# A change to a kernel

A Trainium2 kernel in raw Bass. Each change is traced through the code before it is run; then its result is given, and at the end why.

## The inputs

From the reference program:

~~~python
D_MODEL = 1024
BATCH = 1
SEQ = 512
DEPTH = 2
CTX_LEN = 256
GRID_W = 64
N_MIXERS = 2
N_CONV_LAYERS = (DEPTH + 1) // 2
N_RET_LAYERS = DEPTH // 2
CONV_WIDTH = 31
RET_HEADS = 4
RET_DK = D_MODEL // RET_HEADS
RET_DV = D_MODEL // RET_HEADS
RET_QK = RET_HEADS * RET_DK
RET_V = RET_HEADS * RET_DV
RET_IN = 2 * RET_QK + 3 * RET_V
RET_CHUNK = 128
FFN_DIM = ((8 * D_MODEL // 3 + 127) // 128) * 128
FFN_CONV_WIDTH = 3
ROPE_BASE = 10000.0
NORM_EPS = 1e-6
GN_EPS = 1e-5
kernel_name = "hybrid_conformer_retention_dit"
_drawn_inputs = setup_inputs
def setup_inputs(seed: int = 0) -> dict:
    key = jax.random.key(seed)
    ks = jax.random.split(key, 32)
    f32 = jnp.float32
    d, f = D_MODEL, FFN_DIM
    na, nb = N_CONV_LAYERS, N_RET_LAYERS
    def nrm(k, shape, scale):
        return jax.random.normal(k, shape, f32) * scale
    base_decay = jnp.asarray(np.log(-np.log(1.0 - 2.0 ** (-5.0 - np.arange(RET_HEADS)))), dtype=f32)
    return {
        "x": nrm(ks[0], (BATCH, SEQ, d), 1.0),
        "c": nrm(ks[1], (BATCH, d), 1.0),
        "ctx": nrm(ks[2], (BATCH, CTX_LEN, d), 1.0),
        "c_ctx": nrm(ks[3], (d,), 1.0),
        "ada_w": nrm(ks[4], (DEPTH, d, 6 * d), 0.5 * d ** -0.5),
        "ada_b": nrm(ks[5], (DEPTH, 6 * d), 0.01),
        "norm1_g": 1.0 + nrm(ks[6], (DEPTH, d), 0.02),
        "norm2_g": 1.0 + nrm(ks[7], (DEPTH, d), 0.02),
        "conv_pw1_w": nrm(ks[8], (na, d, 2 * d), d ** -0.5),
        "conv_pw1_b": nrm(ks[9], (na, 2 * d), 0.01),
        "conv_dw_w": nrm(ks[10], (na, CONV_WIDTH, d), CONV_WIDTH ** -0.5),
        "conv_dw_b": nrm(ks[11], (na, d), 0.01),
        "conv_ln_g": 1.0 + nrm(ks[12], (na, d), 0.02),
        "conv_ln_b": nrm(ks[13], (na, d), 0.01),
        "conv_pw2_w": nrm(ks[14], (na, d, d), d ** -0.5),
        "conv_pw2_b": nrm(ks[15], (na, d), 0.01),
        "ret_w_in": nrm(ks[16], (nb, d, RET_IN), d ** -0.5),
        "ret_w_out": nrm(ks[17], (nb, RET_V, d), RET_V ** -0.5),
        "ret_decay_f": base_decay[None, :] + nrm(ks[18], (nb, RET_HEADS), 0.01),
        "ret_decay_b": base_decay[None, :] + nrm(ks[19], (nb, RET_HEADS), 0.01),
        "ret_gn_f": 1.0 + nrm(ks[20], (nb, RET_V), 0.02),
        "ret_gn_b": 1.0 + nrm(ks[21], (nb, RET_V), 0.02),
        "ffn_w_in": nrm(ks[22], (DEPTH, d, 2 * f), d ** -0.5),
        "ffn_dw_w": nrm(ks[23], (DEPTH, FFN_CONV_WIDTH, f), FFN_CONV_WIDTH ** -0.5),
        "ffn_dw_b": nrm(ks[24], (DEPTH, f), 0.01),
        "ffn_w_out": nrm(ks[25], (DEPTH, f, d), f ** -0.5),
        "final_g": 1.0 + nrm(ks[26], (d,), 0.02),
    }
def setup_inputs(seed=0):
    import zlib
    import numpy as np
    out = dict(_drawn_inputs(seed))
    spreads = {}
    factors = {'ada_b': 2.978,
     'norm1_g': 5.068,
     'norm2_g': 6.264,
     'conv_pw1_b': 8.0,
     'conv_dw_b': 8.0,
     'conv_ln_g': 8.0,
     'conv_ln_b': 8.0,
     'conv_pw2_b': 8.0,
     'ret_gn_f': 8.0,
     'ret_gn_b': 8.0,
     'ffn_dw_b': 8.0,
     'final_g': 2.792}
    for name, (base, spread) in spreads.items():
        noise = np.random.default_rng([zlib.crc32(name.encode()), seed]).standard_normal(out[name].shape)
        drawn = base * np.exp(spread * noise) if base else spread * noise
        out[name] = __import__('jax').numpy.asarray(drawn.astype(out[name].dtype))
    for name, factor in factors.items():
        out[name] = (out[name] * factor).astype(out[name].dtype)
    return out
~~~

## The kernel

This version passes the check below. Parts that the changes do not touch are left out, as marked.

~~~python
from contextlib import ExitStack
import concourse.bass as bass
from concourse import mybir
F32 = mybir.dt.float32
F32R = mybir.dt.float32r
ALU = mybir.AluOpType
ACT = mybir.ActivationFunctionType
ds = bass.ds
P = 128
D = 1024
KT = D // P
LAT, CTX = 512, 256
TOK = LAT + CTX
LT, CT = LAT // P, CTX // P
PART = CTX
DEPTH = 2
F = ((8 * D // 3 + 127) // 128) * 128
FT = F // P
# ... lines 19 to 42 left out
PARTS_BEFORE = [sum(NORM_PARTS[:n]) for n in range(7)]
FULL = KT // 2
# ... lines 45 to 52 stand in the diff
S_FFN = FT + KT * (len(CHUNKS) - 1)
S_RET = S_FFN0 + S_FFN + tail_uses(3)
# ... lines 55 to 65 left out
def sq_count(norm, u, t=None):
    if u < FULL and t is None:
        return SQ_BEFORE[norm] + u + 1
    at = 0 if norm == 2 and u < FULL else (3 * FULL if norm == 2 else FULL)
# ... lines 70 to 76 left out
ADA_B = 0
NORM1, NORM2 = 96, 112
PW1_B, DW_B, LN_G, LN_B, PW2_B, FFN_DW_B, FINAL_G, C_COL = 128, 144, 152, 160, 168, 176, 220, 228
# ... lines 80 to 86 stand in the diff
PRODS = ODD_TAPS + ACT_EVEN
DVE_STEPS = DVE_EVEN + EVEN_TAPS
LEAD = EVEN_TAPS - DVE_EVEN
PROD_RING = 4
LAST_ODD = 5
# ... lines 92 to 100 stand in the diff
        def sem(name):
            return stack.enter_context(nc.semaphore(name))
        with ExitStack() as same:
            X_rounded = sb("X_rounded", [P, KT, TOK], F32R, same)
        X = sb("X", [P, KT, TOK])
# ... lines 106 to 114 left out
        tmp = sb("tmp", [P, 2, TOK])
        par = sb("par", [P, 768])
        ident = sb("ident", [P, P])
        mean_of = sb("mean_of", [P, P])
        eps = sb("eps", [P, 2])
        silu_c = sb("silu_c", [P, KT, 32])
        mod = sb("mod", [P, DEPTH, 48, 2])
        gain = sb("gain", [P, DEPTH, 2, KT, 2])
# ... lines 123 to 127 left out
        rrow = sb("rrow", [P, 2, ROWS])
        rcol = sb("rcol", [P, 2, GRID_W])
# ... lines 130 to 136 stand in the diff
            ada = sb("ada", [P, 2, KT // 2, GROUP * P], F32, ph)
            with ExitStack() as start:
                ada_more = sb("ada_more", [P, 2, KT // 2, GROUP * P], F32, start)
                ada_half = sb("ada_half", [P, KT // 2, GROUP * P], F32, start)
# ... lines 141 to 146 left out
            sum_w = sb("sum_w", [P, EVEN_TAPS * KT], F32, ph)
# ... lines 148 to 192 left out
        ada_first = [[ada[:, 0], ada[:, 1]], [ada_more[:, 0], ada_more[:, 1]], [ada_half[:], ada_tail],
                     [ada[:, 0], ada[:, 1]]]
        norm_buf = [tmp[:, 0], tmp[:, 1], sq[:, 0], sq[:, 1]]
# ... lines 196 to 210 left out
        def score_hi(d, at):
            if at >= 8:
                return rot_rounded[:, (2 * d + at - 8) * P:(2 * d + at - 7) * P]
# ... lines 214 to 225 stand in the diff
        def diagonal(n):
            return conv[:, KT - 1, n * P:(n + 1) * P] if n < 6 else ada_row0[:, (n - 6) * P:(n - 5) * P]
        def odd_weight(j, b):
            col = DW_W + KT * (2 * j + 1) + b
            return par[:, col:col + 1]
        def sum_weight(j, b):
            return sum_w[:, KT * j + b:KT * j + b + 1]
        raw_ready = [sem(f"raw_ready{r}") for r in range(RING)]
        first_raw = [sem("first_raw0"), sem("first_raw1")]
        hi_ready = sem("hi_ready")
# ... lines 236 to 254 stand in the diff
        ada_row_ready = sem("ada_row_ready")
# ... lines 256 to 264 stand in the diff
        rows_ready = sem("rows_ready")
        xn_ready = sem("xn_ready")
# ... lines 267 to 277 left out
        sum_w_ready = sem("sum_w_ready")
# ... lines 279 to 340 left out
        def part(t):
            return slice(t * PART, (t + 1) * PART)
        def groups(both):
            return [(0, LATS), (1, CTXS)] if both else [(0, LATS)]
        def stat_bank(norm, t):
            bank = (1, 5, 1)[t] if norm < 2 else 6 + (PARTS_BEFORE[norm] + t) % 2
            return ps[:, bank, 0:PART]
        def modulation_of(norm, t):
            return (0 if norm < 3 else 1), (0 if norm in (0, 3) else 1), t // 2
# ... lines 350 to 355 stand in the diff
            return 4 * FT * layer
        OUT_PS = [[0, 1], [3, 4]]
        def out_cols(half):
            return slice(half * LAT, (half + 1) * LAT)
# ... lines 360 to 369 left out
        def squared(t, j):
            return prod[:, j % 4, 0:PART] if t and j >= 4 else norm_buf[j % 4][:, part(t)]
        def xn(j, cols=slice(0, TOK)):
# ... lines 373 to 407 stand in the diff
                sp.dma_start(dst, src).then_inc(consts_in, 16)
            def load(unit, r, src):
                if not (isinstance(unit, int) and unit < RING):
                    sp.wait_ge(lo_ready, unit - (RING - 1))
# ... lines 412 to 434 left out
            def load_conv(unit):
# ... lines 436 to 438 left out
                else:
                    col = (unit - 2 * KT) * P
                    load(unit, unit % RING, pw2_w[0][:, col:col + P])
            def load_group(m):
# ... lines 443 to 451 stand in the diff
            load_group(4)
            for b in range(KT + 2):
# ... lines 454 to 466 left out
            def store(t, c, half):
                tok = (2 * t + c) * P
                sp.dma_start(out[0][tok:tok + P, out_cols(half)], otok[:, 2 * t + c, out_cols(half)]).then_inc(stored, 16)
            for n in range(4):
                sp.wait_ge(out_by_act, n + 1)
                store(0, n % 2, n // 2)
            for half in range(2):
                sp.wait_ge(out_by_act, 4 + half + 1)
                store(1, 0, half)
                sp.wait_ge(out_by_dve, half + 1)
                store(1, 1, half)
            sp.wait_ge(stored, 16 * KT)
        @block.gpsimd
        def _(pool):
            nc.gpsimd.memset(mean_of[:], 1.0 / D).then_inc(filled, 1)
# ... lines 482 to 488 stand in the diff
                               pw1_w[0][:, col:col + P].rearrange("(k p) n -> p k n", p=P)).then_inc(first_raw[unit], 16)
# ... lines 490 to 499 stand in the diff
            def add_products(b, ns):
                p = b % 2
                for n in ns:
                    at = add_at(b, n)
                    pool.wait_ge(prod_ready, PRODS * b + n + 1)
                    if at:
                        pool.wait_ge(prod_added, at)
# ... lines 507 to 509 left out
                    nc.gpsimd.tensor_tensor(row, row, prod[:, at % PROD_RING, 0:w], ALU.add).then_inc(prod_added, 1)
            def finish_rows(b):
# ... lines 512 to 520 left out
                pool.wait_ge(slot_read[1], S_PW1 // 2 + b + 1)
# ... lines 522 to 553 left out
        def _(pe):
            def mm(o, a, b, first, last):
                return nc.tensor.matmul(o, a, b, start=first, stop=last, skip_group_check=True)
            def slot_free(s, half):
                p = s % 2
                if half is None:
                    half = s // 2
                if not (isinstance(half, int) and half < 1):
                    pe.wait_ge(slot_read[p], half)
# ... lines 563 to 577 left out
            def slot(p, bank):
                return ps[:, 3 * p + bank, :]
# ... lines 580 to 664 left out
            def token_sums(t, tiles):
                bank = 6 + (PARTS_BEFORE[5] + t) % 2
# ... lines 667 to 703 left out
                for c in range(2):
                    out_piece(1, c, 1)
# ... lines 706 to 712 stand in the diff
                    else:
                        pe.wait_ge(ada_in[half], 16 * m - 48)
                    w = ada_first[m][half] if first else ada[:, half]
                    for k in range(KT // 2):
                        o = mm(ps[32 * k:32 * k + 32, 6, :], silu_c[:, half * (KT // 2) + k, :], w[:, k, :],
                               half == 0, half == 1)
                    o.then_inc(ada_done, 1)
            def ada_transposes(m):
                pe.wait_ge(ada_row_ready, m + 1)
                if not isinstance(m, int) or m:
                    pe.wait_ge(mod_sum, m)
# ... lines 724 to 782 stand in the diff
                for q in range(2):
                    b = 2 * i + q
                    if isinstance(i, int) and b == 0:
                        continue
                    for h in range(2):
                        if h == 0:
                            pe.wait_ge(sig_ready, b)
                        else:
                            pe.wait_ge(slot_read[0], b + S_PW1 // 2)
# ... lines 792 to 934 left out
            for h in range(HEADS):
# ... lines 936 to 976 left out
                for d in range(2):
# ... lines 978 to 984 left out
                    for i in range(LT):
                        o = ps[:, 3 + i // 2, (i % 2) * DH:(i % 2 + 1) * DH]
                        js = range(0, i + 1) if d == 0 else range(i, LT)
                        for n, j in enumerate(js):
                            at = sum((LT - a) if d == 0 else (a + 1) for a in range(j)) + (i - j if d == 0 else i)
# ... lines 990 to 1002 left out
        def _(act):
            A = nc.scalar.activation
            def split_hi(unit, r):
                if isinstance(unit, int):
                    if unit >= UNITS:
                        return
                    if unit < 2:
                        act.wait_ge(first_raw[unit], 16)
                    else:
                        act.wait_ge(raw_ready[r], 16 * raw_loads(unit))
                    if unit >= RING:
                        act.wait_ge(unit_done, unit - (RING - 1))
                A(w_hi[:, r, :], w_raw[:, r, :], ACT.Copy).then_inc(hi_ready, 1)
# ... lines 1016 to 1022 left out
            def bank(p, b):
                return ps[:, 3 * p + b, :]
            def square(norm, u, w, t=None):
                cols = slice(0, w) if t is None else part(t)
# ... lines 1027 to 1032 left out
            def root(norm, t):
                act.wait_ge(sq_summed, PARTS_BEFORE[norm] + t + 1)
                A(rstd[:, part(t)], stat_bank(norm, t), ACT.Sqrt, bias=eps[:, 0:1]).then_inc(std_ready, 1)
            def norm_hi(norm, t, tiles):
                n_at = KT * (PARTS_BEFORE[norm] + t)
                def hi(j):
                    b = norm_buf[j % 4][:, part(t)]
                    if norm == 1:
                        act.wait_ge(modulated, KT * t + j + 1)
                        A(H_hi[:, j, part(t)], b, ACT.Copy).then_inc(h_hi_ready, 1)
                    else:
                        A(H_hi[:, j, part(t)], b, ACT.Identity, bias=shift(norm, t, j)).then_inc(h_hi_ready, 1)
# ... lines 1045 to 1056 left out
            def ada_copy(m):
                act.wait_ge(ada_done, 2 * m + 2)
# ... lines 1059 to 1099 stand in the diff
                for n in ns:
                    odd = n >= ACT_EVEN
                    j = n - ACT_EVEN if odd else DVE_EVEN + n
                    col = DW_W + KT * (2 * j + (1 if odd else 0)) + b
# ... lines 1104 to 1107 left out
                    else:
                        at = add_at(b, n)
                        dst = prod[:, at % PROD_RING, 0:HALF if odd else HALF + 1]
                        if at >= PROD_RING:
                            act.wait_ge(prod_added, at - PROD_RING + 1)
# ... lines 1113 to 1117 left out
            def gates(b):
                act.wait_ge(unit_done, 2 * b + 1)
                if b:
                    act.wait_ge(slot_read[0], S_PW1 // 2 + b)
                bias = par[:, PW1_B + KT + b:PW1_B + KT + b + 1]
                A(rstd[:, LATS], bank(0, 1), ACT.Sigmoid, bias=bias)
                A(rstd[:, CTXS], ps[:, 5, 0:CTX], ACT.Sigmoid, bias=bias).then_inc(sig_ready, 1)
# ... lines 1125 to 1175 left out
            def gated_part(p, b, t, gates, bias=None):
                A(tmp[:, p, part(t)], bank(p, b)[:, 0:PART], ACT.Identity, scale=gates[t // 2],
                  bias=0.0 if bias is None else bias[t // 2]).then_inc(slot_read[p], 1)
# ... lines 1179 to 1247 left out
            def last_out_phase(blk, s, x_at):
# ... lines 1249 to 1277 left out
                        act.wait_ge(x_updated, x_at + e + 1)
                        square(5, u, None, t)
# ... lines 1280 to 1286 stand in the diff
                if t < 2:
                    norm_hi(1, t + 1, LN_TILES[i])
                if (t, i) in ((0, 3), (1, 2)):
                    ada_copy(22 + t)
# ... lines 1291 to 1293 left out
            def ffn(blk, s, layer, both, x_at):
                f = 0
                for c_no, n in enumerate(CHUNKS):
                    act.wait_ge(x_updated, x_at)
                    def pairs(i):
# ... lines 1299 to 1402 left out
        def _(dve):
            v = nc.vector
            def bank(p, b):
                return ps[:, 3 * p + b, :]
            def split_lo(unit, r):
                if isinstance(unit, int) and unit >= UNITS:
                    return
                dve.wait_ge(hi_ready, unit + 1)
                v.tensor_tensor(w_lo[:, r, :], w_raw[:, r, :], w_hi[:, r, :].bitcast(F32), ALU.subtract) \
                    .then_inc(lo_ready, 1)
# ... lines 1413 to 1417 left out
            def add_squares(norm, u, w, t=None):
                cols = slice(0, w) if t is None else part(t)
# ... lines 1420 to 1451 left out
            def two(ap):
                return ap.unsqueeze(2).to_broadcast([P, ap.shape[1], 2])
            def ada_sum(m, layer, g):
                dve.wait_ge(ada_T, m + 1)
                v.tensor_reduce(mod[:, layer, GROUP * g:GROUP * (g + 1), :],
                                ps[:, 7, :].rearrange("p (t j c) -> p t c j", j=4, c=32)[:, :, 0:2, :],
                                mybir.AxisListType.X, ALU.add).then_inc(mod_sum, 1)
            def modulation(m, layer, t0, t1, at):
                dve.wait_ge(mod_sum, m + 1)
                v.tensor_tensor(mod[:, layer, t0:t1, :], mod[:, layer, t0:t1, :],
                                two(par[:, ADA_B + 48 * layer + t0:ADA_B + 48 * layer + t1]), ALU.add) \
                    .then_inc(mod_ready, 1)
                at += 1
                dve.wait_ge(mod_ready, at)
                for sub, (col, g) in enumerate(((8, NORM1), (32, NORM2))):
                    if t0 <= col < t1:
# ... lines 1468 to 1490 stand in the diff
                dve.wait_ge(h0_hi_ready, j + 1)
                v.tensor_tensor(H_lo[:, j, :], norm_buf[j % 4], H_hi[:, j, :].bitcast(F32), ALU.subtract) \
                    .then_inc(h0_lo_ready, 1)
            def first_tiles(js):
                first_shifted(js[0])
                for a, j in enumerate(js):
# ... lines 1497 to 1519 stand in the diff
            dve.wait_ge(eye_in, 16)
            for t in range(6):
# ... lines 1522 to 1555 stand in the diff
            for b in upad:
                for lo, hi in ((0, PAD // 2), (PAD // 2 + LAT // 2, CTX_PAD // 2), (CTX_PAD // 2 + CTX // 2, PHASE + 1)):
                    o = v.memset(b.rearrange("p (f m) -> p f m", f=2)[:, :, lo:hi], 0.0)
            o.then_inc(padded, 1)
            pairs = par[:, DW_W:DW_W + 2 * ODD_TAPS * KT].rearrange("p (j f b) -> p j f b", f=2, b=KT)
            v.tensor_tensor(sum_w[:, 0:ODD_TAPS * KT].rearrange("p (j b) -> p j b", b=KT), pairs[:, :, 0, :], pairs[:, :, 1, :],
                            ALU.add).then_inc(sum_w_ready, 1)
            v.tensor_scalar(sum_w[:, ODD_TAPS * KT:], par[:, DW_B:DW_B + KT], 2.0, None, ALU.mult).then_inc(sum_w_ready, 1)
            def sum_done(b, j):
                return (DVE_STEPS - 2) * b + (j + 1 if j < LEAD else 2 * j + 1 - LEAD)
            def even_done(b, j):
                return (DVE_STEPS - 2) * b + 2 * j + LEAD + 2
            def sum_tap(b, j):
                frm = both_phases[:, j:j + HALF]
                if j < ODD_TAPS:
# ... lines 1571 to 1575 left out
                if j == 0:
                    v.tensor_scalar(sum_acc, frm, w, sum_w[:, ODD_TAPS * KT + b:ODD_TAPS * KT + b + 1],
                                    ALU.mult, ALU.add).then_inc(tap_done, 1)
                elif j < EVEN_TAPS - 1:
                    v.scalar_tensor_tensor(sum_acc, frm, w, sum_acc, ALU.mult, ALU.add).then_inc(tap_done, 1)
                else:
                    if b >= 2:
                        dve.wait_ge(conv_ready, b - 1)
                    v.scalar_tensor_tensor(tap_sum[:, b % 2, :], frm, w, sum_acc, ALU.mult, ALU.add)                         .then_inc(slot_read[1], 1)
                    dve.wait_ge(slot_read[1], S_PW1 // 2 + b + 1)
# ... lines 1586 to 1600 left out
            def taps(b, js):
# ... lines 1602 to 1605 left out
            def last_block(b):
                made = (DVE_STEPS - 2) * b
                at = {}
# ... lines 1609 to 1655 left out
            for b in range(KT):
# ... lines 1657 to 1661 left out
                bias = par[:, PW1_B + b:PW1_B + b + 1]
# ... lines 1663 to 1690 left out
            def last_rows(b):
# ... lines 1692 to 1694 left out
                v.tensor_tensor(tap_sum[:, p, :], tap_sum[:, p, :], sum_part, ALU.add).then_inc(last_row, 1)
                dve.wait_ge(prod_added, (PRODS - 2) * KT - LAST_ODD)
                v.tensor_tensor(row, row, odd_part, ALU.add).then_inc(last_row, 1)
                dve.wait_ge(last_row, 2)
                v.tensor_tensor(conv_rows(b)[:, 0, :], even[:, 0:HALF], row, ALU.add).then_inc(last_row, 1)
                dve.wait_ge(last_row, 3)
                v.tensor_tensor(row, row, even[:, 1:HALF + 1], ALU.add).then_inc(last_row, 1)
# ... lines 1702 to 1708 stand in the diff
                for j in range(KT):
                    last = j == KT - 1
                    mean = bank(0, 0)[:, part(t)]
# ... lines 1712 to 1833 left out
            def ln_after(t, i):
                if t < 2:
                    norm_lo(1, t + 1, LN_TILES[i])
                if (t, i) == (0, 2):
                    dve.wait_ge(slot_read[1], S_LN // 2 + 1)
                    dve.wait_ge(ctx_centered, POOL_CENTERS)
                    for j in range(POOL_CENTERS, KT):
                        v.tensor_tensor(conv_part(j, 2), conv_part(j, 2), rstd[:, part(2)], ALU.subtract) \
                            .then_inc(ctx_centered, 1)
# ... lines 1843 to 1851 stand in the diff
            normed(2, 2)
            def ffn(blk, s, layer, both, x_at):
# ... lines 1854 to 1856 left out
                for c_no, n in enumerate(CHUNKS):
                    def pairs(i):
                        for q in range(2):
# ... lines 1860 to 1865 left out
                            dve.wait_ge(g_first, 2 * i + (layer * FT + f + q + 1))
                            streams = [(bank(q, 1), 0, LAT)] + ([(bank(q, 2)[:, CTX:], LAT, CTX)] if both else [])
                            for b, t0, m in streams:
                                v.scalar_tensor_tensor(t[:, t0 + 1:t0 + m], b[:, 0:m - 1], wt[0], t[:, t0 + 1:t0 + m],
                                                       ALU.mult, ALU.add).then_inc(g_taps, 1)
                            for n_s, (b, t0, m) in enumerate(streams):
                                dve.wait_ge(g_taps, 2 * steps * i + (t_at + n_s + 1))
                                v.scalar_tensor_tensor(t[:, t0:t0 + m - 1], b[:, 1:m], wt[1], t[:, t0:t0 + m - 1],
                                                       ALU.mult, ALU.add).then_inc(g_taps, 1)
                            dve.wait_ge(g_silu, 2 * i + (layer * FT + f + q + 1))
# ... lines 1876 to 1929 left out
            for h in range(HEADS):
# ... lines 1931 to 2005 left out
                for d in range(2):
# ... lines 2007 to 2042 left out
                    else:
                        v.tensor_tensor(dst, dst, gate, ALU.mult).then_inc(y_step, 1)
                        dve.wait_ge(y_step, 3 * h + 2)
                        v.tensor_tensor(y_tok, y_tok, dst, ALU.add).then_inc(y_step, 1)
# ... lines 2047 to 2055 stand in the diff
    p = np.arange(P)
    half = DH // 4
    freqs = (10000.0 ** (-np.arange(half, dtype=f) / f(half))).astype(f)
    sign = np.where(p < half, -1.0, 1.0)[:, None]
    def table(pos):
        ang = (pos[None, :].astype(f) * freqs[p % half][:, None]).astype(f).astype(np.float64)
        return np.stack([np.cos(ang), sign * np.sin(ang)], axis=1).astype(f)
    col = np.stack([p, p + LAT - P, CTX - 1 - p, CTX - 1 - P - p, p, p + P], axis=1).astype(f)
    return {
        "eye": np.eye(P, dtype=f),
        "ages": np.broadcast_to(np.arange(LAT, dtype=f), (P, LAT)).copy(),
        "tri_low": (p[None, :] <= p[:, None]).astype(f),
        "tri_up": (p[None, :] >= p[:, None]).astype(f),
        "rope_row": table(np.arange(ROWS)),
        "rope_col": table(np.arange(GRID_W)),
        "token_cols": col,
    }
def kernel(**inputs):
    import numpy as _np
    import concourse.bacc as _bacc
    from concourse import mybir as _mybir
# ... lines 2077 to 2083 stand in the diff
    backbone(nc, *args)
    r = _run(nc, [arrays], core_ids=[0])
    return r.results[0]["out"]
~~~

## The check

Each version is built for the chip and then run in the instruction-level simulator with its race detector on. The run must end, and the outputs must be finite and agree with the reference within bounds. A version can fail by a data race, a semaphore race, a deadlock, NaN or inf, wrong values, a read of memory that it has not written, or a refusal by the build. The simulator fills memory that was never written with NaN and refuses most reads of bytes that still belong to an earlier tile. The race detector takes semaphore waits and drains, with what follows from them, as order. Queue order serves between TensorE's matmuls and transposes, except in the row-tile case below; on another engine it does not order a compute instruction's write after an earlier compute instruction's read, whatever the distance. It also counts as data races, when nothing orders them, two engines on one PSUM bank and 32-partition quadrant, reads included; two matmuls from different row tiles of one tiling mode into one bank and quadrant; and two Pool instructions in which different Q7 cores both read or both write the same 16 partitions, the cores being counted from each operand's start partition. A wait on an engine's compute instruction covers its earlier compute instructions. Most reads of SBUF or PSUM bytes last written under another tensor's name are refused, padding included.

## Change 1, to the kernel above

~~~diff
--- before.py
+++ after.py
@@ -45,8 +45,7 @@
 OUT_BANK = [0, 1, 2, 3]
 def tail_uses(parts):
     return FULL + (KT - FULL) * parts
-S_XT = 0
-S_PW1 = S_XT + 12
+S_PW1 = 0
 S_LN = S_PW1 + 2 * KT
 S_PW2 = S_LN + 2
 S_FFN0 = S_PW2 + 3 * KT
@@ -80,7 +79,7 @@
 DW_W = 256
 FFN_DW_W = 512
 GROUP = 4
-FIRST_GROUPS = [0, 2, 1, 3]
+FIRST_GROUPS = 4
 EVEN_TAPS, ODD_TAPS = (TAPS + 1) // 2, TAPS // 2
 DVE_EVEN = 14
 ACT_EVEN = EVEN_TAPS - DVE_EVEN
@@ -92,9 +91,8 @@
 LAST_SUM = 5
 POOL_SQUARES = 5
 POOL_CENTERS = 2
-def backbone(nc, x, c, ctx_tok, c_ctx, ada_w, ada_b, norm1_g, norm2_g, pw1_w, pw1_b, dw_w, dw_b, ln_g, ln_b,
-             pw2_w, pw2_b, ret_w_in, ret_w_out, decay_f, decay_b, gn_f, gn_b, ffn_w_in, ffn_dw_w, ffn_dw_b,
-             ffn_w_out, final_g, eye, ages, tri_low, tri_up, rope_row, rope_col, token_cols, out):
+def backbone(nc, x_cols, params, ada_groups, pw1_w, pw2_w, ret_w_in, ret_w_out, decay_f, decay_b, gn_f, gn_b,
+             ffn_w_in, ffn_w_out, eye, ages, tri_low, tri_up, rope_row, rope_col, token_cols, out):
     with ExitStack() as stack:
         def sb(name, shape, dt=F32, where=stack):
             return where.enter_context(nc.sbuf_tensor(name, shape, dt))
@@ -130,7 +128,6 @@
         tcol = sb("tcol", [P, 6])
         zeta = sb("zeta", [P, HEADS, 2, CT])
         tok_st = sb("tok_st", [P, 6, 2, 6])
-        tok_mv = sb("tok_mv", [P, 6, 2])
         tok_rstd = sb("tok_rstd", [P, 6])
         with ExitStack() as ph:
             conv = sb("conv", [P, KT, OUTW], F32, ph)
@@ -214,12 +211,11 @@
             if d == 0:
                 return k_rounded[:, at // 2, at % 2 * P:(at % 2 + 1) * P]
             return decay_rounded[:, at // 4, at % 4 * P:(at % 4 + 1) * P]
-        xin = conv[:, :, :].rearrange("p a b -> p (a b)")[:, 0:6 * D].rearrange("p (t d) -> p t d", t=6)
-        prow = tmp[:, :, :].rearrange("p a b -> p (a b)")[:, 0:768].rearrange("p (a b) -> p a b", b=P)
         otok = w_raw[:]
         out_rstd = tok_rstd[:, 0:LT]
         tok_std_row = tok_st[:, 0, 0, 0:1]
         ps = stack.enter_context(nc.psum_tensor("ps", [P, 8, 512], F32))
+        tok_sums = ps[:, 5, 0:6]
         rstd_rows = ps[:, 3:5, :].rearrange("p a b -> p (a b)")[:, 0:TOK]
         sum_acc, even_acc = ps[:, 3, 0:HALF], ps[:, 4, 0:HALF + 1]
         sum_part, odd_part = ps[:, 1, 0:HALF], ps[:, 5, 0:HALF]
@@ -236,19 +232,16 @@
         lo_ready = sem("lo_ready")
         unit_done = sem("unit_done")
         slot_read = [sem("slot_read0"), sem("slot_read1")]
-        par_rows = sem("par_rows")
-        tap_rows = sem("tap_rows")
+        par_in = sem("par_in")
         consts_in = sem("consts_in")
         eye_in = sem("eye_in")
         ages_in = sem("ages_in")
-        tokens_in = [sem("tokens_in0"), sem("tokens_in1"), sem("tokens_in2")]
+        x_in = [sem(f"x_in{n}") for n in range(KT // 2)]
         ada_first_in = [sem(f"ada_first_in{g}") for g in range(4)]
         part_done = sem("part_done")
         stat_sq = sem("stat_sq")
         stat_used = sem("stat_used")
         filled = sem("filled")
-        par_T = sem("par_T")
-        par_ready = sem("par_ready")
         silu_c_ready = sem("silu_c_ready")
         ada_in = [sem("ada_in0"), sem("ada_in1")]
         ada_done = sem("ada_done")
@@ -256,9 +249,8 @@
         ada_T = sem("ada_T")
         mod_sum = sem("mod_sum")
         mod_ready = sem("mod_ready")
-        xT_done = sem("xT_done")
-        tok_stats = sem("tok_stats")
-        tok_var = sem("tok_var")
+        x_squared = sem("x_squared")
+        x_summed = sem("x_summed")
         tok_std = sem("tok_std")
         tok_rstd_ready = sem("tok_rstd_ready")
         diag_ready = sem("diag_ready")
@@ -350,6 +342,8 @@
         def shift(norm, t, j):
             layer, half, m = modulation_of(norm, t)
             return mod[:, layer, 24 * half + j, m:m + 1]
+        def first_shift(j):
+            return 4 * (j // 2) + j % 2
         def conv_part(j, t):
             return conv[:, j, t * PART:(t + 1) * PART] if t < 2 else conv[:, j, CTX_OUT:OUTW]
         def taps_at(layer):
@@ -373,35 +367,16 @@
             return conv[:, j, cols]
         block = stack.enter_context(nc.Block())
         def load_first(eng, m, half):
-            rows = slice(half * D // 2, (half + 1) * D // 2)
-            g = FIRST_GROUPS[m]
-            eng.dma_start(ada_first[m][half], ada_w[0][rows, g * GROUP * P:(g + 1) * GROUP * P]
-                          .rearrange("(k p) n -> p k n", p=P)).then_inc(ada_first_in[m], 16)
+            eng.dma_start(ada_first[m][half], ada_groups[m, half].rearrange("p (k n) -> p k n", n=GROUP * P)) \
+                .then_inc(ada_first_in[m], 16)
         def raw_loads(unit):
             return unit // RING + (0 if unit % RING < 2 else 1)
         @block.sync
         def _(sp):
-            for n, (lo, rows, src) in enumerate([
-                    (C_COL, 8, c.rearrange("b (t p) -> (b t) p", p=P)),
-                    (C_COL + 8, 8, c_ctx.rearrange("(t p) -> t p", p=P)),
-                    (0, 96, ada_b.rearrange("l (t p) -> (l t) p", p=P)),
-                    (NORM1, 16, norm1_g.rearrange("l (t p) -> (l t) p", p=P)),
-                    (NORM2, 16, norm2_g.rearrange("l (t p) -> (l t) p", p=P)),
-                    (PW1_B, 16, pw1_b.rearrange("l (t p) -> (l t) p", p=P)),
-                    (DW_B, 8, dw_b.rearrange("l (t p) -> (l t) p", p=P)),
-                    (LN_G, 8, ln_g.rearrange("l (t p) -> (l t) p", p=P)),
-                    (LN_B, 8, ln_b.rearrange("l (t p) -> (l t) p", p=P)),
-                    (PW2_B, 8, pw2_b.rearrange("l (t p) -> (l t) p", p=P)),
-                    (FFN_DW_B, 44, ffn_dw_b.rearrange("l (t p) -> (l t) p", p=P)),
-                    (FINAL_G, 8, final_g.rearrange("(t p) -> t p", p=P)),
-                    (DW_W, 128, dw_w[0].rearrange("k (t p) -> (k t) p", p=P)[0:128]),
-                    (DW_W + 128, 120, dw_w[0].rearrange("k (t p) -> (k t) p", p=P)[128:248]),
-                    (FFN_DW_W, 66, ffn_dw_w[0].rearrange("k (t p) -> (k t) p", p=P)),
-                    (FFN_DW_W + 128, 66, ffn_dw_w[1].rearrange("k (t p) -> (k t) p", p=P))]):
-                r0 = lo % P
-                sp.dma_start(prow[r0:r0 + rows, lo // P, :], src).then_inc(par_rows if lo < DW_W else tap_rows, 16)
-                if n == 0:
-                    sp.dma_start(ident[:], eye).then_inc(eye_in, 16)
+            sp.dma_start(par[:], params).then_inc(par_in, 16)
+            for n in range(KT // 2):
+                sp.dma_start(X[:, 2 * n:2 * n + 2, :], x_cols[:, 2 * n:2 * n + 2, :]).then_inc(x_in[n], 16)
+            sp.dma_start(ident[:], eye).then_inc(eye_in, 16)
             for dst, src in ((rrow[:], rope_row), (rcol[:], rope_col), (tcol[:], token_cols),
                              (decay_log[:, 0:HEADS], decay_f.to_broadcast([P, HEADS])),
                              (decay_log[:, HEADS:], decay_b.to_broadcast([P, HEADS]))):
@@ -443,9 +418,8 @@
                 layer, g = (m % 2, m // 2 - 2 + (4 if m % 2 == 0 else 0)) if m < 20 else (1, m - 12)
                 for half in range(2):
                     sp.wait_ge(ada_done, 2 * m - 1 + half)
-                    rows = slice(half * D // 2, (half + 1) * D // 2)
-                    sp.dma_start(ada[:, half], ada_w[layer][rows, g * GROUP * P:(g + 1) * GROUP * P]
-                                 .rearrange("(k p) n -> p k n", p=P)).then_inc(ada_in[half], 16)
+                    sp.dma_start(ada[:, half], ada_groups[12 * layer + g, half]
+                                 .rearrange("p (k n) -> p k n", n=GROUP * P)).then_inc(ada_in[half], 16)
             sp.wait_ge(ada_done, 6)
             load_conv(2)
             load_conv(3)
@@ -482,7 +456,7 @@
             nc.gpsimd.memset(eps[:, 0:1], NORM_EPS).then_inc(filled, 1)
             nc.gpsimd.memset(eps[:, 1:2], GN_EPS).then_inc(filled, 1)
             nc.gpsimd.memset(silu_c[:], 0.0).then_inc(filled, 1)
-            pool.wait_ge(tokens_in[0], 32)
+            pool.wait_ge(x_in[1], 16)
             def load_gate_or_value(unit):
                 col = (1 - unit) * D
                 pool.dma_start(w_raw[:, unit, :].rearrange("p (k n) -> p k n", n=P),
@@ -490,10 +464,9 @@
             for m in range(2):
                 for half in range(2):
                     load_first(pool, m, half)
-            load_gate_or_value(0)
+                load_gate_or_value(m)
             for half in range(2):
                 load_first(pool, 2, half)
-            load_gate_or_value(1)
             for half in range(2):
                 pool.wait_ge(ada_done, 1 + half)
                 load_first(pool, 3, half)
@@ -706,7 +679,7 @@
             def ada_products(m):
                 if not isinstance(m, int) or m:
                     pe.wait_ge(ada_row_ready, m)
-                first = isinstance(m, int) and m < 4
+                first = isinstance(m, int) and m < FIRST_GROUPS
                 for half in range(2):
                     if first:
                         pe.wait_ge(ada_first_in[m], 32)
@@ -724,59 +697,39 @@
                 for t in range(GROUP):
                     o = nc.tensor.transpose(ps[:, 7, t * P:(t + 1) * P], ada_row(m)[:, t * P:(t + 1) * P], ident[:])
                 o.then_inc(ada_T, 1)
-            def token_transposes(t):
-                pe.wait_ge(tokens_in[t], 32)
-                for jj in range(KT // 2):
-                    s = S_XT + 4 * t + jj
-                    slot_free(s, None)
-                    for a in range(2):
-                        for tt in range(2):
-                            m = nc.tensor.transpose(slot(s % 2, 0)[:, a * PART + tt * P:a * PART + (tt + 1) * P],
-                                                    xin[:, 2 * t + tt, (2 * jj + a) * P:(2 * jj + a + 1) * P], ident[:])
-                    m.then_inc(xT_done, 1)
-            pe.wait_ge(eye_in, 16)
-            token_transposes(0)
-            token_transposes(1)
-            def par_transposes(blocks, bank):
-                for n, (j, rows) in enumerate(blocks):
-                    m = nc.tensor.transpose(ps[:, bank, n * P:n * P + rows], prow[0:rows, j, :], ident[0:rows, 0:rows])
-                m.then_inc(par_T, 1)
-            pe.wait_ge(par_rows, 16 * 12)
-            par_transposes([(0, 128), (1, 116)], 6)
-            token_transposes(2)
-            pe.wait_ge(silu_c_ready, 2)
-            pe.wait_ge(par_ready, 1)
-            ada_products(0)
-            pe.wait_ge(tap_rows, 16 * 4)
-            par_transposes([(2, 128), (3, 120), (4, 66), (5, 66)], 1)
-            ada_transposes(0)
-            pe.wait_ge(filled, 4)
+            pe.wait_ge(filled, 1)
+            for k in range(KT):
+                pe.wait_ge(x_squared, k + 1)
+                for t in range(6):
+                    m = mm(tok_sums[:, t:t + 1], norm_buf[k % 4][:, t * P:(t + 1) * P], mean_of[:, 0:1],
+                           k == 0 and t == 0, k == KT - 1)
+                m.then_inc(x_summed, 1)
             pe.wait_ge(diag_ready, 1)
-            pe.wait_ge(slot_read[1], S_PW1 // 2)
             mm(ps[:, 3, :], mean_of[:], flat_sq[:, LATS], True, True)
             mm(ps[:, 4, 0:CTX], mean_of[:], flat_sq[:, CTXS], True, True).then_inc(rows_ready, 1)
-            ada_products(1)
-            ada_transposes(1)
+            pe.wait_ge(silu_c_ready, 2)
+            pe.wait_ge(eye_in, 16)
+            ada_products(0)
+            ada_transposes(0)
             def first_block(h, k0, k1):
                 streams = [(slot(0, 1 - h), LATS), (ps[:, 2 if h else 5, 0:CTX], CTXS)]
                 unit_product(h, h, KT, (H_hi, H_lo), streams, (h0_lo_ready, 0), unit_done if k1 == KT else None, k0, k1,
                              value_lat_done if h and k1 == KT else None)
-            for p in range(2):
-                pe.wait_ge(slot_read[p], S_PW1 // 2)
-            first_block(0, 0, 1)
+            first_block(0, 0, 2)
+            ada_products(1)
+            ada_transposes(1)
+            first_block(1, 0, 2)
+            first_block(0, 2, 4)
             ada_products(2)
-            first_block(0, 1, 3)
             ada_transposes(2)
-            first_block(0, 3, 4)
-            pe.wait_ge(par_ready, 2)
+            first_block(1, 2, 4)
+            first_block(0, 4, 6)
             ada_products(3)
-            first_block(1, 0, 1)
             ada_transposes(3)
-            first_block(1, 1, 4)
-            first_block(0, KT // 2, KT - 2)
+            first_block(1, 4, 6)
             ada_products(4)
-            first_block(0, KT - 2, KT)
-            first_block(1, KT // 2, KT)
+            first_block(0, 6, KT)
+            first_block(1, 6, KT)
             ada_transposes(4)
             ada_products(5)
             def pw1_body(i):
@@ -1059,41 +1012,32 @@
                 if not isinstance(m, int) or m:
                     act.wait_ge(ada_T, m)
                 A(ada_row(m), ps[:, 6, :], ACT.Copy).then_inc(ada_row_ready, 1)
-            for t in range(LT):
-                act.dma_start(xin[:, t, :], x[0, t * P:(t + 1) * P, :]).then_inc(tokens_in[t // 2], 16)
-            for t in range(CT):
-                act.dma_start(xin[:, LT + t, :], ctx_tok[0, t * P:(t + 1) * P, :]).then_inc(tokens_in[2], 16)
             act.wait_ge(filled, 4)
-            for s in range(S_PW1):
-                t, jj = s // 4, s % 4
-                if s == 8:
-                    act.wait_ge(par_ready, 1)
-                    for v in range(2):
-                        A(silu_c[:, :, v], par[:, C_COL + 8 * v:C_COL + 8 * v + 8], ACT.Silu).then_inc(silu_c_ready, 1)
-                act.wait_ge(xT_done, s + 1)
-                A(X[:, 2 * jj:2 * jj + 2, part(t)], bank(s % 2, 0).rearrange("p (a n) -> p a n", a=2), ACT.Copy) \
-                    .then_inc(slot_read[s % 2], 1)
-            act.wait_ge(tok_var, 2)
-            A(tok_rstd[:], tok_mv[:, :, 1], ACT.Sqrt, bias=eps[:, 0:1]).then_inc(tok_std, 1)
-            ada_copy(0)
-            ada_copy(1)
-            split_hi(0, 0)
+            act.wait_ge(par_in, 16)
+            for v in range(2):
+                A(silu_c[:, :, v], par[:, C_COL + 8 * v:C_COL + 8 * v + 8], ACT.Silu).then_inc(silu_c_ready, 1)
+            for k in range(KT):
+                act.wait_ge(x_in[k // 2], 16)
+                if k >= 4:
+                    act.wait_ge(x_summed, k - 3)
+                A(norm_buf[k % 4], X[:, k, :], ACT.Square).then_inc(x_squared, 1)
+            act.wait_ge(x_summed, KT)
+            A(tok_rstd[:], tok_sums, ACT.Sqrt, bias=eps[:, 0:1]).then_inc(tok_std, 1)
             def first_hi(j):
-                act.wait_ge(mod_ready, 2 if j < KT // 2 else 4)
+                act.wait_ge(mod_ready, 2 * (j // 2) + 2)
                 act.wait_ge(xn_ready, j + 1)
                 for m, toks in groups(True):
                     a = A(H_hi[:, j, toks], xn(j, toks), ACT.Identity, scale=gain[:, 0, 0, j, m:m + 1],
-                          bias=mod[:, 0, j, m:m + 1])
+                          bias=mod[:, 0, first_shift(j), m:m + 1])
                 a.then_inc(h0_hi_ready, 1)
-            for j in range(KT // 2):
-                first_hi(j)
-            split_hi(1, 1)
-            ada_copy(2)
-            ada_copy(3)
-            for j in range(KT // 2, KT):
-                first_hi(j)
-                if j in (4, 6):
-                    split_hi(j // 2, j // 2)
+            for m in range(FIRST_GROUPS):
+                ada_copy(m)
+                if m < 2:
+                    split_hi(m, m)
+                for j in (2 * m, 2 * m + 1):
+                    first_hi(j)
+            split_hi(2, 2)
+            split_hi(3, 3)
             ada_copy(4)
             act.wait_ge(h0_lo_ready, KT)
             def products(b, ns):
@@ -1280,7 +1224,7 @@
                 token_root(1)
                 for half in range(2):
                     out_row(1, 0, half)
-            act.wait_ge(mod_ready, 7)
+            act.wait_ge(mod_ready, 11)
             def ln_steps(t, i):
                 if (t, i) == (1, 0):
                     root(1, 2)
@@ -1468,23 +1412,23 @@
                         v.scalar_tensor_tensor(gain[:, layer, sub], mod[:, layer, col:col + KT, :], 1.0,
                                                two(par[:, g + KT * layer:g + KT * (layer + 1)]), ALU.add, ALU.mult) \
                             .then_inc(mod_ready, 1)
-            def first_modulation(m, half):
-                dve.wait_ge(mod_sum, m)
-                js = slice(half * GROUP, (half + 1) * GROUP)
+            def first_modulation(m):
+                dve.wait_ge(mod_sum, m + 1)
+                js = slice(2 * m, 2 * m + 2)
                 rows = par[:, ADA_B:ADA_B + 2 * KT].rearrange("p (a j) -> p a j", a=2)[:, :, js]
-                cols = mod[:, 0, 0:2 * KT, :].rearrange("p (a j) c -> p a j c", a=2)[:, :, js, :]
-                v.tensor_tensor(cols, cols, rows.unsqueeze(3).to_broadcast([P, 2, GROUP, 2]), ALU.add).then_inc(mod_ready, 1)
-                dve.wait_ge(mod_ready, 2 * half + 1)
-                v.scalar_tensor_tensor(gain[:, 0, 0, js, :], mod[:, 0, KT + half * GROUP:KT + (half + 1) * GROUP, :], 1.0,
-                                       two(par[:, NORM1 + half * GROUP:NORM1 + (half + 1) * GROUP]), ALU.add, ALU.mult) \
+                cols = mod[:, 0, 4 * m:4 * m + 4, :].rearrange("p (a j) c -> p a j c", a=2)
+                v.tensor_tensor(cols, cols, rows.unsqueeze(3).to_broadcast([P, 2, 2, 2]), ALU.add).then_inc(mod_ready, 1)
+                dve.wait_ge(mod_ready, 2 * m + 1)
+                v.scalar_tensor_tensor(gain[:, 0, 0, js, :], mod[:, 0, 4 * m + 2:4 * m + 4, :], 1.0,
+                                       two(par[:, NORM1 + 2 * m:NORM1 + 2 * m + 2]), ALU.add, ALU.mult) \
                     .then_inc(mod_ready, 1)
-                dve.wait_ge(mod_ready, 2 * half + 2)
+                dve.wait_ge(mod_ready, 2 * m + 2)
             def first_shifted(j):
                 if j >= 4:
                     dve.wait_ge(h0_lo_ready, j - 3)
                 for m, toks in groups(True):
                     o = v.tensor_scalar(norm_buf[j % 4][:, toks], xn(j, toks), gain[:, 0, 0, j, m:m + 1],
-                                        mod[:, 0, j, m:m + 1], ALU.mult, ALU.add)
+                                        mod[:, 0, first_shift(j), m:m + 1], ALU.mult, ALU.add)
                 o.then_inc(h0_shifted, 1)
             def first_lo(j):
                 dve.wait_ge(h0_shifted, j + 1)
@@ -1497,23 +1441,7 @@
                     if a + 1 < len(js):
                         first_shifted(js[a + 1])
                     first_lo(j)
-            for t in range(6):
-                if t % 2 == 0:
-                    dve.wait_ge(tokens_in[t // 2], 32)
-                if t == 4:
-                    dve.wait_ge(par_T, 1)
-                    v.tensor_copy(par[:, 0:244], ps[:, 6, 0:244]).then_inc(par_ready, 1)
-                for half in range(2):
-                    o = v.bn_stats(tok_st[:, t, half, :], xin[:, t, half * 512:(half + 1) * 512])
-            o.then_inc(tok_stats, 1)
-            dve.wait_ge(tok_stats, 1)
-            for t in range(6):
-                o = v.bn_aggr(tok_mv[:, t, :], tok_st[:, t, :, :])
-            o.then_inc(tok_stats, 1)
-            dve.wait_ge(tok_stats, 2)
-            v.tensor_tensor(tok_rstd[:], tok_mv[:, :, 0], tok_mv[:, :, 0], ALU.mult).then_inc(tok_var, 1)
-            dve.wait_ge(tok_var, 1)
-            v.tensor_tensor(tok_mv[:, :, 1], tok_mv[:, :, 1], tok_rstd[:], ALU.add).then_inc(tok_var, 1)
+            dve.wait_ge(par_in, 16)
             dve.wait_ge(tok_std, 1)
             v.reciprocal(tok_rstd[:], tok_rstd[:]).then_inc(tok_rstd_ready, 1)
             dve.wait_ge(tok_rstd_ready, 1)
@@ -1522,34 +1450,22 @@
                 o = v.tensor_scalar(flat_sq[:, t * P:(t + 1) * P], ident[:], tok_rstd[:, t:t + 1], float(D),
                                     ALU.mult, ALU.mult)
             o.then_inc(diag_ready, 1)
-            dve.wait_ge(par_T, 2)
-            v.tensor_copy(par[:, 256:504], ps[:, 1, 0:248])
-            for layer in range(DEPTH):
-                o = v.tensor_copy(par[:, FFN_DW_W + P * layer:FFN_DW_W + P * layer + 66],
-                                  ps[:, 1, 256 + P * layer:256 + P * layer + 66])
-            o.then_inc(par_ready, 1)
-            ada_sum(0, 0, FIRST_GROUPS[0])
-            for p in range(2):
-                dve.wait_ge(slot_read[p], S_PW1 // 2)
             dve.wait_ge(rows_ready, 1)
             def normed_rows(js):
                 for j in js:
                     v.tensor_tensor(xn(j), X[:, j, :], rstd_rows, ALU.mult).then_inc(xn_ready, 1)
                 dve.wait_ge(xn_ready, js[-1] + 1)
-            normed_rows(range(KT // 2))
-            dve.wait_ge(par_ready, 2)
-            ada_sum(1, 0, FIRST_GROUPS[1])
-            first_modulation(2, 0)
-            first_shifted(0)
-            split_lo(0, 0)
-            first_lo(0)
-            first_tiles(range(1, KT // 2))
-            split_lo(1, 1)
-            normed_rows(range(KT // 2, KT))
-            ada_sum(2, 0, FIRST_GROUPS[2])
-            ada_sum(3, 0, FIRST_GROUPS[3])
-            first_modulation(4, 1)
-            first_tiles(range(KT // 2, KT))
+            normed_rows(range(KT))
+            for m in range(FIRST_GROUPS):
+                ada_sum(m, 0, m)
+                first_modulation(m)
+                if m < 2:
+                    first_shifted(2 * m)
+                    split_lo(m, m)
+                    first_lo(2 * m)
+                    first_tiles([2 * m + 1])
+                else:
+                    first_tiles([2 * m, 2 * m + 1])
             split_lo(2, 2)
             split_lo(3, 3)
             dve.wait_ge(h0_lo_ready, KT)
@@ -1702,7 +1618,7 @@
                 dve.wait_ge(last_row, 4)
                 v.tensor_tensor(conv_rows(b)[:, 1, :], tap_sum[:, p, :], row, ALU.subtract).then_inc(conv_ready, 1)
             last_rows(KT - 1)
-            modulation(18, 0, 16, 48, 4)
+            modulation(18, 0, 16, 48, 8)
             v.tensor_tensor(pw2_gb[:], mod[:, 0, 16:24, :], two(par[:, PW2_B:PW2_B + KT]), ALU.mult) \
                 .then_inc(mod_ready, 1)
             def center(t):
@@ -1843,9 +1759,9 @@
                 if (t, i) in ((0, 3), (1, 1), (2, 1)):
                     ada_sum(21 + t, 1, 9 + t)
                 if (t, i) == (2, 1):
-                    modulation(23, 1, 0, 48, 7)
+                    modulation(23, 1, 0, 48, 11)
             by_parts(2 * PW2, 0, S_PW2, 0, 0, 3, 2, ln_before, ln_after)
-            dve.wait_ge(mod_ready, 10)
+            dve.wait_ge(mod_ready, 14)
             by_parts(2 * PW2 + FULL, FULL, S_PW2, 0, 3 * FULL, 3, 2, tail_before(2), tail_after(2))
             split_lo(2 * PW2 + 11, 3)
             recip(2, 2)
@@ -2047,9 +1963,29 @@
             y_parts(HEADS - 1)
             out_phase_norm(RET_OUT, S_RET_OUT, X_RET_OUT, False, 4)
             ffn(FFN1, S_FFN1, 1, False, X_FFN1)
-_INS = ["x", "c", "ctx", "c_ctx", "ada_w", "ada_b", "norm1_g", "norm2_g", "conv_pw1_w", "conv_pw1_b", "conv_dw_w",
-        "conv_dw_b", "conv_ln_g", "conv_ln_b", "conv_pw2_w", "conv_pw2_b", "ret_w_in", "ret_w_out", "ret_decay_f",
-        "ret_decay_b", "ret_gn_f", "ret_gn_b", "ffn_w_in", "ffn_dw_w", "ffn_dw_b", "ffn_w_out", "final_g"]
+_PLAIN = ["conv_pw1_w", "conv_pw2_w", "ret_w_in", "ret_w_out", "ret_decay_f", "ret_decay_b", "ret_gn_f", "ret_gn_b",
+          "ffn_w_in", "ffn_w_out"]
+def laid_out(inputs):
+    import numpy as np
+    def columns(name):
+        return np.asarray(inputs[name]).reshape(-1, P).T
+    params = np.zeros((P, 768), np.float32)
+    for at, name in ((ADA_B, "ada_b"), (NORM1, "norm1_g"), (NORM2, "norm2_g"), (PW1_B, "conv_pw1_b"), (DW_B, "conv_dw_b"),
+                     (LN_G, "conv_ln_g"), (LN_B, "conv_ln_b"), (PW2_B, "conv_pw2_b"), (FFN_DW_B, "ffn_dw_b"),
+                     (FINAL_G, "final_g"), (C_COL, "c"), (C_COL + KT, "c_ctx"), (DW_W, "conv_dw_w")):
+        rows = columns(name)
+        params[:, at:at + rows.shape[1]] = rows
+    taps = columns("ffn_dw_w").reshape(P, DEPTH, 3 * FT)
+    for layer in range(DEPTH):
+        params[:, FFN_DW_W + P * layer:FFN_DW_W + P * layer + 3 * FT] = taps[:, layer]
+    tokens = np.concatenate([np.asarray(inputs["x"])[0], np.asarray(inputs["ctx"])[0]])
+    x_cols = np.ascontiguousarray(tokens.reshape(TOK, KT, P).transpose(2, 1, 0))
+    w = np.asarray(inputs["ada_w"])
+    first = w[0][:, 0:2 * D].reshape(D, 2, FIRST_GROUPS, 2 * P).transpose(0, 2, 1, 3).reshape(D, 2 * D)
+    both = np.concatenate([first, w[0][:, 2 * D:], w[1]], axis=1)
+    groups = np.ascontiguousarray(both.reshape(2, KT // 2, P, 24, GROUP * P).transpose(3, 0, 2, 1, 4)
+                                  .reshape(24, 2, P, KT // 2 * GROUP * P))
+    return [("x_cols", x_cols), ("params", params), ("ada_groups", groups)]
 def shape_constants():
     import numpy as np
     f = np.float32
@@ -2077,7 +2013,7 @@
     from concourse.bass_utils import run_bass_kernel_spmd as _run
     nc = _bacc.Bacc("TRN2", target_bir_lowering=False, num_devices=1)
     arrays, args = {}, []
-    for name, a in [(n, _np.ascontiguousarray(inputs[n])) for n in _INS] + list(shape_constants().items()):
+    for name, a in laid_out(inputs) + [(n, _np.ascontiguousarray(inputs[n])) for n in _PLAIN] + list(shape_constants().items()):
         arrays[f"in_{name}"] = a
         args.append(nc.dram_tensor(f"in_{name}", a.shape, _mybir.dt.from_np(a.dtype), kind="ExternalInput").ap())
     args.append(nc.dram_tensor("out", (1, LAT, D), _mybir.dt.float32, kind="ExternalOutput").ap())
~~~

### Trace

1. Inventory, in diff order.
- `S_XT` goes and `S_PW1 = 0`. `FIRST_GROUPS` becomes the count 4. The signature takes `x_cols, params, ada_groups`.
- `tok_mv`, `xin` and `prow` go. `tok_sums = ps[:, 5, 0:6]` is new.
- Semaphores `par_in`, `x_in[4]`, `x_squared`, `x_summed` replace the `par_rows`/`par_T`/`xT_done`/`tok_stats`/`tok_var` family.
- `first_shift(j)` is added. `load_first` and `load_group` read `ada_groups`.
- SP loads `par`, `X` and `ident` directly. Pool waits on `x_in[1]` and loads gate and value weights earlier.
- PE: transposes go, token sums on bank 5 arrive, `first_block` is recut into pairs of k.
- ACT: squares, root, per-group `ada_copy`/`first_hi`; a `mod_ready` wait goes 7→11.
- DVE: statistics and par copies go, a per-group `first_modulation` arrives; `mod_ready` bases go 4→8, 7→11, 10→14.
- Host: `laid_out`, `_PLAIN`, argument list.

2. Slot counts. `S_PW1` was 12, with six reads on each of `slot_read[0]` and `[1]`; those increments are removed. Now `S_PW1 // 2` is 0. Parity is kept (12 and 0 are both even). `S_LN` is 16, so DVE's `S_LN // 2 + 1` is 9. `slot_free` skips below 1. PE in `pw1_body` waits `b + S_PW1 // 2`, which is 1 at b=1, and `gates(b)` waits b only `if b`. Counts and constants drop by the same six.

3. Host layout of `params`. `columns` gives [128, rows]: `ada_b` 96 columns at 0, `norm1_g` 16 at 96, `norm2_g` 16 at 112, `conv_pw1_b` 16 at 128, then 8s at 144, 152, 160, 168, then 44 at 176, 8 at 220, c at 228, c_ctx at 236. `conv_dw_w` has 31*8=248 columns at 256. FT is 22, so `ffn_dw_w` has 132 columns, split 66 at 512 and 66 at 640. These match the old row offsets, and all 768 columns are written.

4. Host layout of `x_cols`. `reshape(768, 8, 128).transpose(2,1,0)` is [p, k, token], the layout of `X[:, k, token]`, latents first.

5. Host layout of `ada_groups`. The first 2048 columns become [d, m, a, 256]: group m holds shift tiles 2m, 2m+1, then scale tiles 2m, 2m+1. `ada_sum(m, 0, m)` puts them in mod tiles 4m..4m+3. For j=5, `first_shift` gives 4*2+1=9: group 2, second shift tile, right. The gain reads 4m+2:4m+4. Does any later reader use the old places of tiles 0..15 in layer 0? `shift` for norm 2 reads from column 24, and `modulation(18, 0, 16, 48, 8)` starts at 16, so no printed one does. For m=4 `load_group` gives layer 0, g=4, index 4; m=5 gives index 12. The reshape (2,4,128,24,512) transposed to (24,2,128,4,512) matches `"p (k n) -> p k n"`.

6. Arguments. `laid_out` yields x_cols, params, ada_groups; `_PLAIN` then follows the signature's order through `ffn_w_out`, then the seven constants, then out. Aligned.

7. Token sums. Are the six columns legal, with `start` only at k==0, t==0? Each output is 128 partitions by one fp32 column in bank 5. The Trainium skill's PSUM page says the first matmul's start clears the written bits of the whole 2 KiB bank over the quadrants written, and a matmul without it overwrites where the bit is clear. So t=1..5 at k=0 overwrite, and k=1..7 add. Output [token, 0] is the sum over features of x² times 1/D, a true mean of squares. The later `* float(D)` diagonal times `mean_of` again gives rstd in each row.

8. Buffer ring. Square k=4 rewrites `norm_buf[0]` after `x_summed >= 1`; k=7 rewrites `norm_buf[3]` after 4. PE waits `x_squared >= k+1` each time. ACT reads `tok_sums` after `x_summed >= 8`. The diagonals overwrite `sq` behind `tok_std`, which follows all of PE's reads. DVE waits `eye_in` before `ident`.

9. `mean_of` under `filled >= 1`: its memset is the first increment on Pool. ACT waits 4 before eps and silu_c; PE waits `silu_c_ready >= 2` before reading `silu_c`. The old PE wait of 4 is thereby carried.

10. Bank 5 reuse. `first_block(0, ...)` writes `ps[:, 5, 0:CTX]`. Could it meet ACT's read of `tok_sums`? The read increments `tok_std`, DVE then raises `diag_ready`, and PE has waited on that. Banks 3 and 4 are read by DVE's eight `normed_rows` before any `h0_lo_ready`, hence before pw1 proper. Banks 6 and 7 keep the ada handshakes.

11. DVE reading `X` with no direct `x_in` wait: `rows_ready` follows PE's sums, which follow `x_squared`, which follows ACT's waits on all four `x_in`. Covered. `par` has its own waits on ACT and DVE; ordering of any unprinted Pool reader cannot be shown.

12. Deadlock walk.
- m=0: PE products(0), transposes(0); ACT copy, `split_hi(0)`, `first_hi(0,1)` at `mod_ready >= 2`; DVE makes `lo_ready` 1 and `h0_lo_ready` 2, enough for `first_block(0,0,2)`.
- m=1: products(1) needs `ada_row_ready` 1; unit 1's low half comes after `ada_sum(1)`, which PE feeds before `first_block(1,0,2)`. `first_block(0,2,4)` needs `h0_lo_ready` 4, made in the same trip.
- m=2: tile 4 waits `h0_lo_ready >= 1`, `mod_ready >= 6`; both reachable.
- m=3: Pool's reload of `ada` waits `ada_done` 1 and 2, passed; `first_block(0,6,KT)` follows `ada_transposes(3)`. `ada_copy(4)` needs `ada_done` 10, from products(4), whose load waits 7 and 8. The raws for units 2 and 3 wait `ada_done >= 6`, reached at group 2. No cycle.

13. `ada_tail`, the second half of group 2, is defined in left-out lines. The load of units 2 and 3 still follows `ada_done >= 6`, `first_hi(4)` still follows `ada_copy(2)`, and DVE's tiles 4 and 5 follow `ada_sum(2)`. The pad memsets follow `ada_sum(3)`, after PE's products of all four groups.

14. `mod_ready` totals: four groups by two is 8. Then the add (9), gain (10), `pw2_gb` (11): ACT's 11. Then add and two gains: 14, DVE's 14. Inside `first_modulation`, waits 2m+1 and 2m+2 run 1,2 … 7,8. A stale count in a left-out line cannot be excluded.

15. `tok_st` loses its bn_stats writer, but `tok_std_row` still names it. The later root presumably writes that column first; the lines are left out and show no fault. `unit_product`'s body is unseen too, but the calls keep contiguous k ranges and end at KT once per unit, unit 0 first.

16. Weighing. No printed line gives a race, cycle or misplaced column. The riskiest new access is bank 5 serving `tok_sums` and then the first gate product; `pe.wait_ge(diag_ready, 1)` closes it. The remaining risk lies in unseen lines. The forecast is a pass.

Verdict before the run: it passes the check (chance of passing: 85 in 100).

### Result

The version passed the check. It also gave the right result on a Trainium2 chip.

## Why change 1 passed

A near version failed with a data race:

~~~text
RaceCondition: Single-core race (core 0)
WRITE(ada_half) without proper synchronization with prior op WRITE(sum_w) which is DVE instruction #1, but this WRITE is only synchronized with DVE instructions through #0. The current op is SDMA packets on SWDGE queue 0 (qPoolDynamic) engines 0,1,2,3,4,5,6,7,8,9,10,11,12,13,14,15 (#6 on engine 0).
Prior Instruction I-12232 : DVE TensorTensor wait:S[par_in]>=16 out=[dt.float32@sum_w_set:[[128, 128], [1, 120]]] in=[dt.float32@par_set+256:[[768, 128], [16, 15], [1, 8]], dt.float32@par_set+264:[[768, 128], [16, 15], [1, 8]]] op=AluOpType.add  update:S[sum_w_ready]++1
[cut]
~~~

From that version to this one:

~~~diff
--- before.py
+++ after.py
@@ -1443,8 +1443,4 @@
                     first_lo(j)
             dve.wait_ge(par_in, 16)
-            pairs = par[:, DW_W:DW_W + 2 * ODD_TAPS * KT].rearrange("p (j f b) -> p j f b", f=2, b=KT)
-            v.tensor_tensor(sum_w[:, 0:ODD_TAPS * KT].rearrange("p (j b) -> p j b", b=KT), pairs[:, :, 0, :], pairs[:, :, 1, :],
-                            ALU.add).then_inc(sum_w_ready, 1)
-            v.tensor_scalar(sum_w[:, ODD_TAPS * KT:], par[:, DW_B:DW_B + KT], 2.0, None, ALU.mult).then_inc(sum_w_ready, 1)
             dve.wait_ge(tok_std, 1)
             v.reciprocal(tok_rstd[:], tok_rstd[:]).then_inc(tok_rstd_ready, 1)
@@ -1478,4 +1474,8 @@
                     o = v.memset(b.rearrange("p (f m) -> p f m", f=2)[:, :, lo:hi], 0.0)
             o.then_inc(padded, 1)
+            pairs = par[:, DW_W:DW_W + 2 * ODD_TAPS * KT].rearrange("p (j f b) -> p j f b", f=2, b=KT)
+            v.tensor_tensor(sum_w[:, 0:ODD_TAPS * KT].rearrange("p (j b) -> p j b", b=KT), pairs[:, :, 0, :], pairs[:, :, 1, :],
+                            ALU.add).then_inc(sum_w_ready, 1)
+            v.tensor_scalar(sum_w[:, ODD_TAPS * KT:], par[:, DW_B:DW_B + KT], 2.0, None, ALU.mult).then_inc(sum_w_ready, 1)
             def sum_done(b, j):
                 return (DVE_STEPS - 2) * b + (j + 1 if j < LEAD else 2 * j + 1 - LEAD)
~~~

The place most easily broken is reused SBUF. `ada_more` and `ada_half` belong to the inner stack `start`. `sum_w` is allocated afterwards, and the message shows that its bytes overlap those of `ada_half`. No early DVE instruction may therefore write `sum_w`.

In the near version the `sum_w` writes stood right after `dve.wait_ge(par_in, 16)`. That wait covers only the parameter load. The message reports the SWDGE write of `ada_half` as unordered with the DVE TensorTensor that waits on `S[par_in]>=16` and increments `sum_w_ready`. If the DMA lands second, the tap sums are lost. If the DVE write lands second while the weights are still needed, the weights are damaged. Neither outcome was run.

In this version the same lines follow `o.then_inc(padded, 1)`, behind the `FIRST_GROUPS` loop. The DMA raises `ada_first_in[2]`; PE waits for 32 and reads the weights in `ada_products(2)`; ACT's `ada_copy(2)` waits `ada_done` and raises `ada_row_ready`; PE's `ada_transposes(2)` raises `ada_T` to 3; DVE's `ada_sum(2, 0, 2)` waits for it through `dve.wait_ge(ada_T, m + 1)`. The starting kernel had the lines in the same late place, behind its own `ada_sum(2, 0, FIRST_GROUPS[2])`. The deciding rule, that a DMA write and a DVE write to the same bytes under two names must be ordered by semaphore waits or drains, with what follows from them, comes from the message and the check's description.

The trace in hindsight. The forecast was right. Step 13 came nearest to the main risk: it places the pad memsets behind `ada_sum(3)`, after PE's products of all four groups. It names only the pad memsets and never `sum_w`, the tensor in the near version's message, though the same chain covers both. Step 13 for `ada_tail`, step 14 for a stale count, and step 15 for `tok_std_row` and the body of `unit_product` rested on left-out lines. The pass settles those doubts for the simulator, and the chip gave the right result as well.

To carry over. When parameters arrive earlier and waits are removed from a startup sequence, check each early write to a tensor allocated after an inner stack closed: it must be ordered, by semaphore waits or drains and what follows from them, behind the last DMA and the last reader of the tensors that held those bytes, and a wait for the load of its own inputs, as on `par_in` here, need not give that order.
